# A change to a kernel

A Trainium2 kernel in raw Bass. Each change is traced through the code before it is run; then its result is given, and at the end why.

## The inputs

From the reference program:

~~~python
D_MODEL = 1024
BATCH = 1
SEQ = 512
DEPTH = 2
N_EVEN = (DEPTH + 1) // 2
N_ODD = DEPTH // 2
Q_BLOCK = 128
RMS_EPS = 1e-6
NEG_INF = -1e30
FOX_HEADS = 8
FOX_HEAD_DIM = 64
FOX_WIDTH = FOX_HEADS * FOX_HEAD_DIM
FORGET_BIAS_MEAN = 3.0
MLA_HEADS = 8
MLA_NOPE_DIM = 64
MLA_ROPE_DIM = 32
MLA_V_DIM = 64
MLA_Q_RANK = 384
MLA_KV_RANK = 256
ROPE_THETA = 10000.0
EVEN_IN_WIDTH = 3 * FOX_WIDTH + FOX_HEADS + MLA_Q_RANK + MLA_KV_RANK + MLA_ROPE_DIM
EVEN_MIX_WIDTH = FOX_WIDTH + MLA_HEADS * MLA_V_DIM
DIFF_HEADS = 8
DIFF_HEAD_DIM = 64
DIFF_V_DIM = 2 * DIFF_HEAD_DIM
ODD_IN_WIDTH = 4 * DIFF_HEADS * DIFF_HEAD_DIM + DIFF_HEADS * DIFF_V_DIM
ODD_MIX_WIDTH = DIFF_HEADS * DIFF_V_DIM
D_FF = 2816
CONV_WIDTH = 3
DEPTH_2 = 1
N_MIXERS = 2
DN_HEAD_DIM = 128
DN_HEADS = D_MODEL // DN_HEAD_DIM
DN_WIDTH = DN_HEADS * DN_HEAD_DIM
DN_CONV = 4
DN_CHUNK = 64
DN_IN = 4 * DN_WIDTH + 2 * DN_HEADS
SWA_HEAD_DIM = 64
SWA_HEADS = D_MODEL // SWA_HEAD_DIM
WINDOW = 128
def setup_inputs(seed=0):
    out = dict(first_inputs(seed))
    for name, value in second_inputs(seed + 1).items():
        if name != "x":
            out[name + "_2"] = value
    return out
def setup_inputs(seed=0):
    import zlib
    import numpy as np
    out = dict(_drawn_inputs(seed))
    spreads = {}
    factors = {'odd_lambda_k1': 2.72,
     'ffn_conv_b': 3.096,
     'norm_mix_2': 6.371,
     'norm_mlp_2': 18.443,
     'norm_final_2': 8.071,
     'dn_norm_w_2': 23.086}
    for name, (base, spread) in spreads.items():
        noise = np.random.default_rng([zlib.crc32(name.encode()), seed]).standard_normal(out[name].shape)
        drawn = base * np.exp(spread * noise) if base else spread * noise
        out[name] = jnp.asarray(drawn.astype(out[name].dtype))
    for name, factor in factors.items():
        out[name] = (out[name] * factor).astype(out[name].dtype)
    return out
~~~

## The kernel

This version passes the check below. Parts that the changes do not touch are left out, as marked.

~~~python
from contextlib import ExitStack
import numpy as np
import concourse.bass as bass
import concourse.mybir as mybir
F32 = mybir.dt.float32
F32R = mybir.dt.float32r
LOG_EXP = "natural_log_exp_and_others"
ACT = mybir.ActivationFunctionType
ALU = mybir.AluOpType
AX = mybir.AxisListType
P = 128
SEQ, DM = 512, 1024
# ... lines 13 to 19 left out
NEG = -1e30
# ... lines 21 to 31 left out
STREAMS += [("dn_qkv", 12, 2048), ("dn_z", 4, 2048), ("dn_out", 4, 2048)]
# ... lines 33 to 72 left out
    def tick(self, name, event=None, by=1):
        s = self.sem(name)
        self.count[name] += by
        if event is not None:
            assert self.open is not None or self.again or event not in self.found, event
            self.found.setdefault(event, (name, self.count[name], 0))
            if self.open is not None:
                self.open.append((event, self.count[name]))
        return s, by
    def at(self, event, i=None):
        if self.known is None:
            return self.sem("first_build"), 1
        name, value, stride = self.known[event]
        if i is None:
            return self.sem(name), value
        return self.sem(name), i * stride + value
# ... lines 89 to 99 left out
        before, self.open = dict(self.count), []
# ... lines 101 to 110 left out
def build(nc, dram, known):
    ctx = ExitStack()
    with ctx:
        ev = Events(nc, ctx, known)
        tick, at = ev.tick, ev.at
# ... lines 116 to 142 left out
        ident, ones, window = const[:, 0:P], const[:, P:2 * P], const[:, 2 * P:]
        eps = small[:, 60:61]
        rinv = dg[:].rearrange("p t n -> p (t n)")
# ... lines 146 to 164 left out
        qkv, S, dconst, tok, lt, dec, attnBlk, kTok = stage([
            ("qkv", [P, 24, SEQ]), ("S", [P, H, P]), ("dconst", [P, 784]), ("tok", [P, 24, 32]),
# ... lines 167 to 171 left out
        identD, maskD = sb("identD", [P, P], F32R), sb("maskD", [P, 64], F32R)
        kTok_at = base + 4 * (24 * SEQ + H * P + 784 + 24 * 32 + 6 * SEQ)
        wba, gate_sums = sb("wba", [P, 2 * P], F32, kTok_at), sb("gate_sums", [P, SEQ], F32, kTok_at + 4 * 2 * P)
        oH, oL = sb("oH", [P, KT, SEQ], F32R, base), sb("oL", [P, KT, SEQ], F32R, base + 4 * 16 * SEQ)
        wide_at = {"ffn0_up0": (10752, 18944), "ffn1_up0": (10752, 18944), "odd_in": (59456, 20480), "dn_qkv": (59456, 20480)}
        wide = {name: [sb(f"{name}_second{f}", [P, SLOT], F32R, base + at_) for f, at_ in enumerate(ats)] for name, ats in wide_at.items()}
        late_half = {name: [sb(f"{name}_late{f}", [P, SLOT // 2], F32R, base + at_) for f, at_ in enumerate((67648, 28672))]
                     for name in ("odd_in", "dn_qkv")}
        xT = ss
        prefix, chunk_mask, firsts, eye, pick = (dconst[:, 0:P], dconst[:, P:2 * P], dconst[:, 320:384], dconst[:, 704:768],
                                                 dconst[:, 768:784])
        merges = [dconst[:, 384 + 64 * m:448 + 64 * m] for m in range(5)]
# ... lines 184 to 191 left out
        bank = [ctx.enter_context(nc.psum_tensor(f"bank{b}", [P, 512], F32)) for b in range(8)]
# ... lines 193 to 257 left out
            return qkv[:, 16 + 2 * p + n // 4, P * (n % 4):P * (n % 4) + P]
        def four_values(p, f):
            return qkv[:, 16 + 2 * p + f, :].rearrange("p (n d) -> p n d", n=4)
        def quarters(p):
            return qkv[:, 4 * p:4 * p + 4, :].rearrange("p t (n a i) -> p (t n) a i", n=2, a=4)
        def outputs(p, f):
            return qkv[:, 4 * p + 2 * f:4 * p + 2 * f + 2, :].rearrange("p t (n c) -> p (t n) c", n=2)[:, :, 64:192]
        def home(l):
            w, j = l // 6, l % 6
            kind, e = j // 2, j % 2
            if kind == 2:
                return qkv[:, 16 + 2 * w:18 + 2 * w, :].rearrange("p t (n e i) -> p (t n) e i", n=4, e=2)[:, :, 1 - e]
            return quarters(w)[:, :, (1 + e, 3 * e)[kind]]
        def z_pair(p):
            return (qkv[:, 16:18, :], qkv[:, 18:20, :], y[:, 0:2, :], y[:, 2:4, :])[p]
        def z_tile(l):
            return z_pair(l // 2)[:, l % 2, :]
        def z_half(p, f):
            return z_pair(p)[:, :, 256 * f:256 * f + 256]
        def state_event(p, n, e):
            return f"scan.state{p}.{n - 1}.{e}"
        def conv_slot(l):
            return 8 * (l - 5)
        def first_tap(l):
            return {7: 3, 10: 2}[l] if l in (7, 10) else 1
        def tap_slots(l):
            return (10, 11, 12) if l == 4 else (4, 5, 6) if l == 7 else (first_tap(l) + 1, 4, 6)
# ... lines 285 to 290 stand in the diff
            return 204 + 3 * (n - 4) + f if p == 3 and n >= 4 else 184 + 5 * n + (0, 2, 4)[f] if p == 3 else 48 * p + 40 + 2 * (3 * n + f)
        def scans_at(t, f):
            return [(p, n) for p in range(4) for n in range(8) if scan_slot(p, n, f) == t]
        def halves_at(t, slots):
            return [(i // 2, i % 2) for i in range(8) if slots[i] == t]
        def o_half(buf, p, f):
            return buf[:, 2 * p:2 * p + 2, 256 * f:256 * f + 256]
        squared_at = [scan_slot(p, 4 * f + 3, 2) + (2 if (p, f) != (3, 1) else 1) for p in range(4) for f in range(2)]
        scaled_at = [168, 172, 178, 182, 194, 197, 213, 219]
        back_at = [170, 174, 182, 186, 198, 202, 214, 220]
        roots = [(slice(0, 16), 143, 154, (1, 1)), (slice(16, 24), 187, 190, (2, 1)),
                 (slice(24, 28), 207, 211, (3, 0)), (slice(28, 32), 217, 218, (3, 1))]
        out_begin = ([(u, tl, k) for u in range(2) for tl in range(2) for k in range(6)]
                     + [(u, tl, k) for u in range(2) for tl in range(2) for k in (6, 7)])
        def diff_slot(h, i):
            n = TT - 1 - i
            return ((45, 56, 68, 84, 116, 132, 163, 178)[h] + (3, 3, 4, 4, 4, 4, 3, 3)[h] * n)
        def value_slot(h, i):
            n = TT - 1 - i
            return max(diff_slot(h, i) + 10, 48 * (h // 2 + 1) + 2 + n)
        def diff_tiles(t, delay):
            return [(h, i) for h in range(H) for i in reversed(range(TT)) if diff_slot(h, i) + delay == t]
        def value_tiles(t):
            return [(h, i) for h in range(H) for i in reversed(range(TT)) if value_slot(h, i) == t]
        def heads_at(t, delay):
            return [h for h in range(H) if value_slot(h, 0) + delay == t]
        def head_of(u):
# ... lines 318 to 385 left out
        def _(pe):
# ... lines 387 to 579 left out
            def spread_tokens(b, col, blocks_=TT):
                for t in range(blocks_):
                    last = mm(bank[b][:, t * P:(t + 1) * P], stat[:, col + t:col + t + 1].to_broadcast([P, P]), ident,
# ... lines 583 to 631 left out
            def pair_turn(m):
                i = TT - 1 - m % 4
                for e in range(2):
# ... lines 635 to 639 left out
                    for j in range(i + 1):
                        last = nc.tensor.transpose(bank[4 + e][:, j * P:(j + 1) * P], pair_tile(e, i)[:, j * P:(j + 1) * P], ident)
# ... lines 642 to 774 left out
            def ffn(l):
                for g in range(2):
                    stream2(f"ffn{l}_up{g}", first=f"ffn_pre{l}" if g == 0 else None)
                    stream_down(f"ffn{l}_down{g}", FF_GROUPS[g], up=f"ffn{l}_up{g}",
                                post=(f"ffn_post{l}", ("odd_in", "dn_qkv")[l]) if g else None)
# ... lines 780 to 791 left out
            def diff_turn(h, i):
# ... lines 793 to 799 left out
                for j in range(i + 1):
                    last = nc.tensor.transpose(bank[4][:, j * P:(j + 1) * P], ptile(probO, h, 0, i)[:, j * P:(j + 1) * P], ident)
# ... lines 802 to 812 left out
            def diff_back(h):
# ... lines 814 to 818 left out
                for t in range(TT):
                    last = nc.tensor.transpose(bank[5][:, t * P:(t + 1) * P], sq[:, h % 2, t * P:(t + 1) * P], ident)
# ... lines 821 to 860 left out
                        pe.wait_ge(*at(f"diff.biased{H - 1}.0.1"))
                if k in (0, 6, 7):
                    pe.wait_ge(*at(f"diff.lo{max(5, k)}"))
                in_step("odd_out", u, tl, k, 2 * u + tl, dH, dL)
            last_units("odd_out", lambda u, tl, k, b: in_step("odd_out", u, tl, k, b, dH, dL), "mix_post1",
                       lambda k: (dH[:, k, :], dL[:, k, :]))
            ffn(1)
            def squares_summed(what, p, out):
                pe.wait_ge(*at(f"dn.{what}sq{p}"))
                for n in range(8):
                    for g in range(4):
                        o = P * (n % 4) + 32 * g
                        last = mm(out[quarter(g), n:n + 1], sq[:, n // 4, o:o + 32], ones[:, 0:1], start=True, stop=True)
                last.then_inc(*tick("dn_scalar_pe", f"dn.{what}sum{p}"))
            n0, t0 = UNIT0["dn_qkv"], TILE0["dn_qkv"]
            pe.wait_ge(w_split, n0 + 1)
            first_two_units("mix2", "ffn_post1", "ffn1_down1", "dn_qkv")
            def third(tl, k):
                if (tl, k) == (0, 3):
                    token_sums("mix2", "mix2.ss")
                if (tl, k) == (0, 6):
                    spread("mix2")
                if (tl, k) == (0, 7):
                    pe.wait_ge(*at("dn.wba"))
                    for kk in range(KT):
                        last = mm(bank[7][quarter(kk % 4), :], wba[:, 32 * kk:32 * kk + 32], x[:, kk, :], start=kk < 4, stop=kk >= 4,
                                  skip_group_check=True)
                    last.then_inc(*tick("dn_gate_pe", "dn.ba_rows"))
                if (tl, k) == (1, 5):
                    pe.wait_ge(*at("dn.ba_scaled"))
                    for n in range(8):
                        for g in range(4):
                            e, o = g // 2, 64 * n + 32 * (g % 2)
# ... lines 894 to 900 stand in the diff
                n, l = UNIT0[name] + u, 2 * u + tl
                if k == 0:
                    if tl == 0:
                        pe.wait_ge(w_split, n + 1)
                    if (name, u) == ("dn_qkv", 3):
                        pe.wait_ge(evac, t0 + tl + 1)
                    else:
                        pe.wait_ge(evac, TILE0[name] + l - 1)
                c = slice(k * 256 + tl * P, k * 256 + tl * P + P)
                last = three(bank[tl][:], (wH[n % 2][:, c], wL[n % 2][:, c]), (hH[:, k, :], hL[:, k, :]), k == 0, k == KT - 1)
# ... lines 911 to 916 stand in the diff
                    mm(bank[6][:, 96:128], chunk_mask, tok[:, 17, :], start=True, stop=True)
                    for e in range(2):
                        last = mm(bank[6][:, 256 + 32 * e:288 + 32 * e], chunk_mask[:, 64 * e:64 * e + 1].to_broadcast([P, P]),
                                  tok[:, 17, :], start=True, stop=True)
                    last.then_inc(*tick("dn_gate_pe", "dn.gc"))
                if t == 7:
                    pe.wait_ge(*at("dn.gc_copied"))
                    pe.wait_ge(*at("dn.lnss0"))
                    nc.tensor.transpose(bank[7][0:32, 0:P], tok[:, 1, :], ident).then_inc(*tick("dn_gate_pe", "dn.rows_turned"))
            def key_scalars(p, t):
                if p and t == 38:
                    pe.wait_ge(*at(f"dn.bv{p - 1}.1"))
                    pe.wait_ge(*at(f"dn.silu{6 * p + 1}"))
                    grams(p, 4, 0, f"dn.kk{p}")
            def grams(p, b, kind, event):
                for n in range(8):
                    for e in range(2):
                        last = mm(bank[b][part(e), chunk(n)], key(p, e, n), (key, query)[kind](p, e, n), start=True, stop=True)
                last.then_inc(*tick("dn_prep_pe", event))
            def small(b, left, right, event):
                for n in range(8):
                    for e in range(2):
                        last = mm(bank[b][part(e), chunk(n)], left[part(e), chunk(n)], right[part(e), chunk(n)], start=True, stop=True)
                last.then_inc(*tick("dn_prep_pe", event))
            def small_blocks(b, left, right, event, tiles=((0, 0), (1, 1), (2, 2), (3, 3))):
                for n in range(8):
                    for g, h in tiles:
                        i, j = (64 * n + 32 * (c % 2) for c in (h, g))
                        last = mm(bank[b][quarter(h), j:j + 32], left[quarter(g), i:i + 32], right[quarter(g), j:j + 32],
                                  start=True, stop=True)
                last.then_inc(*tick("dn_prep_pe", event))
            def to_tokens(p, f, kind, event):
                for n in range(4):
                    last = nc.tensor.transpose(bank[4][:, n * P:(n + 1) * P], (value if kind else keys)(p, 4 * f + n), ident)
                last.then_inc(*tick("dn_prep_pe", event))
            def prep(p, t):
                if t == 0:
                    if p == 0:
                        pe.wait_ge(evac, t0 + 6)
                        pe.wait_ge(*at("dn.rows"))
                        for n in range(8):
                            for e in range(2):
                                mm(bank[2][part(e), chunk(n)], ident[0:32, n:n + 1].to_broadcast([32, 64]), rowsG[:, part(e)],
                                   start=n == 0, stop=False, skip_group_check=True)
                        last = mm(blocks(bank[2][:]), identD[:], over_chunks(maskD[:]), start=False, stop=True, skip_group_check=True)
                        last.then_inc(*tick("dn_prep_pe", "dn.spread0"))
                        grams(p, 3, 0, f"dn.kk{p}")
                    else:
                        pe.wait_ge(*at(f"dn.y{p - 1}.5"))
                        pe.wait_ge(*at(f"dn.silu{6 * p + 3}"))
                        grams(p, 2, 1, f"dn.qk{p}")
                if t == 4 and p == 0:
                    pe.wait_ge(*at(f"dn.din{p}"))
# ... lines 970 to 976 stand in the diff
                            pe.wait_ge(*at(f"dn.attn{p}"))
                        if rnd < 5:
# ... lines 979 to 985 stand in the diff
                        elif rnd < 5:
                            small_blocks(3, dec, yT, f"dn.xx{p}.{rnd}")
                        else:
                            small_blocks(2, dec, yT, f"dn.xx{p}.{rnd}", ((1, 0), (3, 2)))
                if t == 10:
                    pe.wait_ge(*at(f"dn.qs{p}"))
                    to_tokens(p, 0, 0, f"dn.k{p}.0")
                if t == 14:
                    pe.wait_ge(*at(f"dn.kt{p}.0"))
                    to_tokens(p, 1, 0, f"dn.k{p}.1")
                if t == 18:
                    pe.wait_ge(*at(f"dn.kt{p}.1"))
                    pe.wait_ge(*at(f"dn.silu{6 * p + 5}"))
                    to_tokens(p, 0, 2, f"dn.v{p}.0")
                if t == 22:
                    pe.wait_ge(*at(f"dn.bv{p}.0"))
                    to_tokens(p, 1, 2, f"dn.v{p}.1")
            def scan_read(p, n):
                for e in range(2):
                    pe.wait_ge(*at(state_event(p, n, e)))
                    if e:
                        pe.wait_ge(*at(f"scan.o{p}.{n - 1}"))
                    mm(bank[5 + e][:, P * e:P * e + P], key_query(p, e, n), S[:, 2 * p + e, :], start=True, stop=True)\
                        .then_inc(*tick("scan_pe", f"scan.ws{p}.{n}.{e}"))
            def scan_solve(p, n):
                if n == 0:
# ... lines 1012 to 1033 left out
            def head_back(p, f):
# ... lines 1035 to 1037 left out
                for n in range(4):
                    last = nc.tensor.transpose(bank[4][:, n * P:(n + 1) * P], output(p, 4 * f + n), ident)
                last.then_inc(*tick("dn_back_pe", f"dn.back{p}.{f}"))
            for t in range(208 + len(out_begin)):
# ... lines 1042 to 1054 left out
                if t < 144:
                    dense("dn_qkv", 3 + t // 16, t % 16 // 8, t % 8)
# ... lines 1057 to 1074 left out
            def turned(t, ks):
                for kk in ks:
                    last = nc.tensor.transpose(bank[(5, 0)[t % 2] + kk // 4][:, kk % 4 * P:kk % 4 * P + P], y[:, kk, t * P:(t + 1) * P], ident)
# ... lines 1078 to 1128 left out
        def _(act):
            def a(out, in_, func, **kw):
                return nc.scalar.activation(out, in_, func, **kw)
# ... lines 1132 to 1161 left out
            def root(tag):
                act.wait_ge(*at(f"{tag}.sum{KT - 1}"))
                if tag in wide_sums:
                    inverse_root(rinv, bank[6][:], DM, f"{tag}.log", f"{tag}.kept")
# ... lines 1166 to 1228 left out
            def half_root(post, f):
# ... lines 1230 to 1234 left out
                inverse_root(rinv[:, token_half(f)], bank[5 + f][:, token_half(f)], DM, f"{post}.log{f}", f"{post}.inverse{f}")
# ... lines 1236 to 1453 left out
            def ffn(l):
                post_pre(("even_out", "odd_out")[l], False, f"mix_post{l}", f"ffn_pre{l}", f"ffn{l}_up0")
                for g in range(2):
# ... lines 1457 to 1473 left out
                    else:
                        normed_out(f"ffn{l}_down1", True, ("odd_in", "dn_qkv")[l])
# ... lines 1476 to 1505 left out
            hi_early("odd_in", 3)
            act.wait_ge(*at("lam.gain"))
            for t in range(40, 12 * 16 + 32):
                if t % 16 in (2, 3) and t < 12 * 16 + 16:
                    u = t // 16 + 1
                    hi_early(*(("odd_in", u) if u < 12 else ("odd_out", u - 12)), f=t % 16 - 2)
                if t == 12 * 16 + 15:
                    act.wait_ge(*at("diff.back6"))
                    hi_half(UNIT0["odd_out"] + 2, 0)
                for h, i in diff_tiles(t, 1):
                    diff_exp(h, i)
                for h, i in diff_tiles(t, 7):
                    diff_copy(h, i)
                for h in heads_at(t, 1):
                    diff_square(h)
                for h in heads_at(t, 3):
                    if h % 2:
                        diff_root(h // 2)
                for h in heads_at(t, 9):
                    if h % 2:
                        diff_hi(h - 1)
                for h in heads_at(t, 12):
                    if h % 2:
                        diff_hi(h)
            normed_out("odd_out", False, "ffn1_up0")
            ffn(1)
# ... lines 1532 to 1540 stand in the diff
                    act.wait_ge(*at(f"dn.silu{l - 2}"))
                a(y[:, l % 2, :], y[:, 2 + l % 2, :], ACT.Copy, scale=conv_col(3, l)).then_inc(*tick("dn_conv_act", f"dn.tap3.{l}"))
            def silu(l):
                act.wait_ge(*at(f"dn.tap0.{l}"))
                a(home(l), blocks(y[:, l % 2, :]), ACT.Silu).then_inc(*tick("dn_conv_act", f"dn.silu{l}"))
            def silu_z(l):
                evacuated("dn_z", l)
                a(z_tile(l), z_tile(l), ACT.Silu).then_inc(*tick("dn_z_act", f"dn.silu_z{l}"))
            def squares_of(what, p, kind, *clear):
                act.wait_ge(*at(f"dn.silu{6 * p + 2 * kind + 1}"))
                for event in clear:
                    act.wait_ge(*at(event))
                a(sq[:].rearrange("p a (n e i) -> p (a n) e i", n=4, e=2), quarters(p)[:, :, 1:3] if kind == 0 else quarters(p)[:, :, 0:4:3],
                  ACT.Square).then_inc(*tick("dn_sq_act", f"dn.{what}sq{p}"))
            def key_norm(p):
                act.wait_ge(*at(f"dn.ksum{p}"))
                a(lnss[:, p, :], lnss[:, p, :] if p else bank[7][:, 0:8], ACT.Ln, bias=eps)\
                    .then_inc(*tick("dn_scalar_act", f"dn.lnss{p}"))
            def key_exponents(p):
                act.wait_ge(*at(f"dn.exponents{p}"))
                for e in range(2):
                    last = a(key_size[part(1 - e), 8 * p:8 * p + 8], lnss[part(e), p, :], ACT.Exp, scale=0.5)
                last.then_inc(*tick("dn_scalar_act", f"dn.size{p}"))
                a(expo[:, p, 1, :], expo[:, p, 1, :], ACT.Exp).then_inc(*tick("dn_scalar_act", f"dn.expo{p}"))
            def softplus():
                act.wait_ge(*at("dn.z"))
                a(gates_abs, gates_raw, ACT.Abs).then_inc(*tick("dn_gate_act", "dn.abs"))
# ... lines 1568 to 1570 left out
                a(gates_abs, gates_abs, ACT.Exp, scale=-1.0).then_inc(*tick("dn_gate_act", "dn.expabs"))
                act.wait_ge(*at("dn.expabs"))
                a(gates_abs, gates_abs, ACT.Ln, bias=1.0).then_inc(*tick("dn_gate_act", "dn.ln"))
            def gates(t):
                if t == 5:
# ... lines 1576 to 1578 left out
                    last.then_inc(*tick("dn_gate_act", "dn.totals"))
                    a(tok[:, 2, :], tok[:, 1, :], ACT.Exp).then_inc(*tick("dn_gate_act", "dn.egc"))
# ... lines 1581 to 1599 left out
                    if t == 11 + 4 * f:
                        act.wait_ge(*at(f"dn.k{p}.{f}"))
                        a(kTok[:, p % 2, 4 * f:4 * f + 4, :], bank[4][:].rearrange("p (n d) -> p n d", n=4), ACT.Copy)\
                            .then_inc(*tick("dn_prep_act", f"dn.kt{p}.{f}"))
            def scan(p, n):
                if n == 0:
                    act.wait_ge(*at(f"dn.expo{p}"))
                act.wait_ge(*at(f"scan.v{p}.{n}"))
                if n < 7:
                    for e in range(2):
                        last = a(vBlk[part(e), e, :], bank[5][part(e), 2 * P:3 * P], ACT.Copy, scale=expo[part(e), p, 1, n:n + 1])
                    last.then_inc(*tick("scan_act", f"scan.vd{p}.{n}"))
                a(vNew[:], bank[5][:, 2 * P:3 * P], ACT.Copy).then_inc(*tick("scan_act", f"scan.vn{p}.{n}"))
            def scan_read(p, n):
                act.wait_ge(*at(f"scan.ws{p}.{n}.1"))
                for e in range(2):
                    rows = part(e)
                    a(output(p, n)[rows, :], bank[5 + e][rows, P * e:P * e + P], ACT.Copy, scale=tok[rows, 2, 8 * p + n:8 * p + n + 1])\
                        .then_inc(*tick("scan_act", f"scan.read{p}.{n}.{e}"))
            def o_squared(p, f):
                act.wait_ge(*at(f"scan.o{p}.{4 * f + 3}"))
                act.wait_ge(*at(f"dn.os2.{f}" if p == 3 else f"dn.qsum{p + 1}"))
                a(sq[:, f, :].rearrange("p (n d) -> p n d", n=4), outputs(p, f), ACT.Square).then_inc(*tick("dn_sq_act", f"dn.osq{p}.{f}"))
            def head_hi(p, f):
                act.wait_ge(*at(f"dn.gated{p}.{f}"))
                a(o_half(oH, p, f), z_half(p, f), ACT.Copy).then_inc(*tick("dn_back_act", f"dn.hi{p}.{f}"))
# ... lines 1626 to 1631 stand in the diff
            for l in (2, 3):
                tap3(l)
            silu(2)
            softplus()
            key_norm(0)
            tap3(4)
            silu(3)
            for t in range(208 + len(out_begin)):
                for p, n in scans_at(t, 0):
                    if n:
                        scan_read(p, n)
                for p, n in scans_at(t, 1):
                    scan(p, n)
                gates(t)
                if t == 10:
                    gate_rows_out()
                for p in range(1, 4):
                    if t == prep_slot(p - 1) + 8:
                        gate_rows_in(p)
                for p in range(4):
                    prep(p, t - prep_slot(p))
                for l in range(4, 24):
                    if t == conv_slot(l) + first_tap(l) and l > 4:
                        tap3(l)
                    if t == conv_slot(l) + (8 if l > 4 else 14):
                        silu(l)
# ... lines 1658 to 1678 left out
                if (t % 16 in (3, 5) and t < 192) or t in (196, 197, 209, 213):
                    u, f = t // 16 + 4, (t % 16 // 5 if t < 208 else t // 213)
                    hi_early(*(("dn_qkv", u) if u < 12 else ("dn_z", u - 12) if u < 16 else ("dn_out", u - 16)), f=f)
# ... lines 1682 to 1744 left out
        def _(dve):
# ... lines 1746 to 1763 left out
            def lo_next(name, i, s, per=2, last=False, early=0):
                if early == 4 and isinstance(i, int):
                    if ahead(name, i, s) is not None:
                        lo_early(name, ahead(name, i, s))
# ... lines 1768 to 1773 left out
            def inverse_kept(tag, name):
                if tag in ("mix_pre0", "mlp2"):
                    lo_early(name, 2)
                if tag in wide_sums:
                    dve.wait_ge(*at(f"{tag}.kept"))
                else:
                    dve.wait_ge(*at(f"{tag}.spread"))
                    chain(nc.vector.tensor_copy(rinv, bank[6][:]), "norm_dve", f"{tag}.kept")
# ... lines 1782 to 1784 left out
            def lo_early(name, u=1):
                n = UNIT0[name] + u
                lo(n, n % 2)
# ... lines 1788 to 1807 left out
            def post_pre(prev, down, post, tag, name):
                whole = slice(0, SEQ)
                n1 = UNIT0[name] + 1
                def scaled(k, cols, event):
                    return stt(y[:, k, cols], y[:, k, cols], v(post, k), rinv[:, cols], ALU.mult, ALU.mult)\
# ... lines 1813 to 1853 left out
                for n, k in enumerate(order):
                    if n == 0:
                        continue
                    if n == 4:
                        lo_early(name, 2)
# ... lines 1859 to 1972 left out
            def even_evict(l):
# ... lines 1974 to 1980 left out
                elif u in (1, 2, 4, 8):
                    g = (1, 2, 4, 8).index(u)
                    ins = stt((qF, kF)[tl][:, g, :], b[:], (0.125, 1.0)[tl], rinv, ALU.mult, ALU.mult)
                else:
                    ins = tt(misc[:] if l == 0 else cqRaw[:, {1: 0, 10: 1, 11: 2, 12: 3, 13: 4}[l], :], b[:], rinv, ALU.mult)
# ... lines 1986 to 2080 left out
            def ffn(l):
                post_pre(("even_out", "odd_out")[l], False, f"mix_post{l}", f"ffn_pre{l}", f"ffn{l}_up0")
                for g in range(2):
                    name = f"ffn{l}_up{g}"
                    early = 4 * (g == 0)
                    for i in ev.loop(dve, looped(name, 2), peel=peels(name) if early else 0):
                        for s in range(2):
# ... lines 2088 to 2091 left out
                            tt(gate, bank[b0][:], rinv, ALU.mult).then_inc(evac, 1)
# ... lines 2093 to 2099 left out
                            tt(mid, bank[b0 + 1][:], rinv, ALU.mult).then_inc(evac, 1)
# ... lines 2101 to 2109 left out
                    else:
                        normed_out(f"ffn{l}_down1", True, ("odd_in", "dn_qkv")[l])
                if l == 0:
                    post_pre("ffn0_down1", True, "ffn_post0", "mix_pre1", "odd_in")
                else:
                    post_pre("ffn1_down1", True, "ffn_post1", "mix2", "dn_qkv")
# ... lines 2116 to 2127 left out
            def odd_evict(l):
# ... lines 2129 to 2139 left out
                if tl == 0:
                    stt(qk[:, h % 2, 0, :], b[:], 0.125 * 2.0 ** (h + 1), rinv, ALU.mult, ALU.mult).then_inc(evac, 1)
                else:
                    tt(qk[:, h % 2, 1, :], b[:], rinv, ALU.mult).then_inc(evac, 1)
# ... lines 2144 to 2191 left out
            lo_early("odd_in", 3)
# ... lines 2193 to 2221 left out
            tt(w8, w8, v("mix2", 0, KT).unsqueeze(2).to_broadcast([P, KT, 32]), ALU.mult).then_inc(*tick("dn_gate_dve", "dn.wba"))
            def evicted(l):
                done("dn_qkv", l)
# ... lines 2225 to 2227 left out
                tt(y[:, 2 + l % 2, :], bank[b][:], rinv, ALU.mult).then_inc(evac, 1)
            def taps(ls):
                for tap in (2, 1, 0):
                    for l in ls:
                        d = 3 - tap
                        dve.wait_ge(*at(f"dn.tap{tap + 1}.{l}"))
                        stt(y[:, l % 2, d:], y[:, 2 + l % 2, 0:SEQ - d], conv_col(tap, l), y[:, l % 2, d:],
                            ALU.mult, ALU.add).then_inc(*tick("dn_conv_dve", f"dn.tap{tap}.{l}"))
            def evicted_z(l):
# ... lines 2237 to 2239 left out
                tt(z_tile(l), bank[l % 2][:], rinv, ALU.mult).then_inc(evac, 1)
            def tap(l, n):
                d = 3 - n
                dve.wait_ge(*at(f"dn.tap{n + 1}.{l}"))
                stt(y[:, l % 2, d:], y[:, 2 + l % 2, 0:SEQ - d], conv_col(n, l), y[:, l % 2, d:],
                    ALU.mult, ALU.add).then_inc(*tick("dn_conv_dve", f"dn.tap{n}.{l}"))
            def gate_inputs():
                dve.wait_ge(*at("dn.ba"))
                by8 = bank[6][:, 0:64].rearrange("p (n k) -> p k n", k=8)
                tt(gates_raw, by8, v("dt_bias", 0, 8).unsqueeze(2).to_broadcast([P, 8, 8]), ALU.add)\
                    .then_inc(*tick("dn_gate_dve", "dn.z"))
            def gate_logs():
                dve.wait_ge(*at("dn.z"))
                dve.wait_ge(*at("dn.ln"))
                chain(stt(gates_raw, gates_raw, 0.0, gates_abs, ALU.max, ALU.add), "dn_gate_dve", "dn.softplus")
                stt(gates_log, gates_raw, -1.0, coef.unsqueeze(2).to_broadcast([P, 8, 8]), ALU.mult, ALU.mult)\
                    .then_inc(*tick("dn_gate_dve", "dn.gates"))
            def gates(t):
                if t == 2:
                    dve.wait_ge(*at("dn.gates"))
                    dve.wait_ge(*at("dn.gc"))
                    chain(nc.vector.tensor_copy(tok[:, 1, :], bank[6][:, 64:96]), "dn_gate_dve", "dn.gc_copied")
                    quad = [tok[:, m, :].rearrange("p (q n) -> p q n", q=4) for m in (16, 1)]
                    chain(tt(base_k[:, :, 0, :], quad[1], quad[0], ALU.subtract), "dn_gate_dve", "dn.begun")
                    tt(base_k[:, :, 1, :], bank[6][:, 96:128].rearrange("p (q n) -> p q n", q=4), base_k[:, :, 0, :], ALU.subtract)\
                        .then_inc(*tick("dn_gate_dve", "dn.base"))
                    key_base(0)
                if t == 9:
# ... lines 2268 to 2270 left out
                    last.then_inc(*tick("dn_gate_dve", "dn.minus"))
                if t == 7:
                    dve.wait_ge(*at("dn.rows_turned"))
                    nc.vector.tensor_copy(rowsG[:], bank[7][0:32, 0:P]).then_inc(*tick("dn_gate_dve", "dn.rows"))
# ... lines 2275 to 2280 left out
                nc.vector.tensor_reduce(lnss[:, p, :], blocks(sq[:, 0, :]), AX.X, ALU.add).then_inc(*tick("dn_scalar_dve", f"dn.ksum{p}"))
            def key_base(p):
                dve.wait_ge(*at(f"dn.lnss{p}"))
                dve.wait_ge(*at("dn.base"))
                tt(shift[:, p, :], lnss[:, p, :], base_k[:, p, 0, :], ALU.add).then_inc(*tick("dn_scalar_dve", f"dn.shift{p}"))
                tt(expo[:, p, 1, :], base_k[:, p, 1, :], lnss[:, p, :], ALU.subtract).then_inc(*tick("dn_scalar_dve", f"dn.exponents{p}"))
            def prep(p, t):
                yp = yT
                if t == (-4 if p else 0):
                    dve.wait_ge(*at(f"dn.masked{p}" if p else "dn.spread0"))
                    dve.wait_ge(*at(f"dn.shift{p}"))
                    tt(blocks(dec[:]), blocks(gcB[:] if p else bank[2][:]), over_free(shift[:, p, :]), ALU.subtract)\
                        .then_inc(*tick("dn_prep_dve", f"dn.din{p}"))
                if t == (1 if p else 2):
                    dve.wait_ge(*at(f"dn.kk{p}"))
                    dve.wait_ge(*at(f"dn.dec{p}"))
                    chain(tt(lt[:], bank[4 if p else 3][:], dec[:], ALU.mult), "dn_prep_dve", f"dn.lt{p}")
                    chain(tt(blocks(yp), blocks(lt[:]), over_chunks(firsts), ALU.mult), "dn_prep_dve", f"dn.first{p}")
                    chain(tt(blocks(yp), over_chunks(eye), blocks(yp), ALU.subtract), "dn_prep_dve", f"dn.y{p}.0")
                    nc.vector.transpose(xT[:], yp).then_inc(*tick("dn_prep_dve", f"dn.x{p}.0"))
                if t == 4:
                    dve.wait_ge(*at(f"dn.qk{p}"))
                    for e in range(2):
                        last = tt(attnBlk[part(e), p % 2, :, part(e)], blocks(bank[2][part(e), :]), blocks(dec[part(e), :]), ALU.mult)
                    last.then_inc(*tick("dn_prep_dve", f"dn.attn{p}"))
                if t == 8:
                    dve.wait_ge(*at(f"dn.qsum{p}"))
# ... lines 2308 to 2318 stand in the diff
                            chain(tt(yp, yp, bank[3][:], ALU.subtract), "dn_prep_dve", f"dn.y{p}.{rnd}")
                            nc.vector.transpose(xT[:], yp).then_inc(*tick("dn_prep_dve", f"dn.x{p}.{rnd}"))
                            if rnd == 4:
                                for e in range(2):
                                    last = nc.vector.tensor_copy(yBlk[part(1 - e), p % 2, :, part(e)], blocks(yp[part(e), :]))
                                last.then_inc(*tick("dn_prep_dve", f"dn.most{p}"))
                        else:
                            dve.wait_ge(*at(f"dn.most{p}"))
                            for e in range(2):
                                last = ts(yBlk[quarter(2 - 2 * e), p % 2, :, 64 * e + 32:64 * e + 64], blocks(bank[2][quarter(2 * e), :])[:, :, 32:64],
                                          -1.0, None, ALU.mult)
                            last.then_inc(*tick("dn_prep_dve", f"dn.y{p}.{rnd}"))
                for f in range(2):
                    if t == 19 + 4 * f:
                        dve.wait_ge(*at(f"dn.v{p}.{f}"))
                        dve.wait_ge(*at(f"dn.size{p}"))
                        b4 = key_size[:, 8 * p + 4 * f:8 * p + 4 * f + 4].unsqueeze(2).to_broadcast([P, 4, P])
                        tt(four_values(p, f), bank[4][:].rearrange("p (n d) -> p n d", n=4), b4,
                           ALU.mult).then_inc(*tick("dn_prep_dve", f"dn.bv{p}.{f}"))
            def scan_right(p, n):
                if n == 1:
                    dve.wait_ge(*at("dn.minus"))
                for e in range(2):
                    dve.wait_ge(*at(f"scan.ws{p}.{n}.{e}"))
                    rows = part(1 - e)
                    last = stt(R[rows, :], bank[5 + e][rows, P * e:P * e + P], minus_egc[rows, p, n:n + 1], value(p, n)[rows, :], ALU.mult, ALU.add)
                last.then_inc(*tick("scan_dve", f"scan.r{p}.{n}"))
# ... lines 2346 to 2360 left out
                    stt(S[:, h, :], S[:, h, :], gl[:, h, n:n + 1], bank[7][:, P * e:P * e + P], ALU.mult, ALU.add)\
                        .then_inc(*tick("scan_dve", f"scan.state{p}.{n}.{e}"))
                dve.wait_ge(*at(f"scan.read{p}.{n}.1"))
                dve.wait_ge(*at(f"scan.at{p}.{n}"))
                tt(output(p, n), output(p, n), bank[6][:, 0:P], ALU.add).then_inc(*tick("scan_dve", f"scan.o{p}.{n}"))
            def o_summed(p, f):
                dve.wait_ge(*at(f"dn.osq{p}.{f}"))
                o = 8 * p + 4 * f
                nc.vector.tensor_reduce(o_sums[:, o:o + 4], sq[:, f, :].rearrange("p (n d) -> p n d", n=4), AX.X, ALU.add)\
                    .then_inc(*tick("dn_scalar_dve", f"dn.os{p}.{f}"))
            def o_scaled(p, f):
                o = 8 * p + 4 * f
                dve.wait_ge(*at(f"dn.inverse{max(p, 1)}.{f if p == 3 else 1}"))
                tt(outputs(p, f), outputs(p, f), o_inv[:, o:o + 4].unsqueeze(2).to_broadcast([P, 4, P]), ALU.mult)\
                    .then_inc(*tick("dn_back_dve", f"dn.scaled{p}.{f}"))
            def o_gated(p, f):
                dve.wait_ge(*at(f"dn.back{p}.{f}"))
                dve.wait_ge(*at(f"dn.silu_z{2 * p + 1}"))
                turned = bank[4][:].rearrange("p (n e i) -> p e n i", n=4, e=2)
                for e in range(2):
                    z = z_half(p, f)[:, e, :].rearrange("p (n i) -> p n i", n=4)
                    last = stt(z, turned[:, e], v("dn_norm"), z, ALU.mult, ALU.mult)
                last.then_inc(*tick("dn_back_dve", f"dn.gated{p}.{f}"))
            def head_lo(p, f):
                dve.wait_ge(*at(f"dn.hi{p}.{f}"))
                tt(o_half(oL, p, f), z_half(p, f), o_half(oH, p, f).bitcast(F32), ALU.subtract)\
# ... lines 2387 to 2403 stand in the diff
            gate_logs()
            for t in range(208 + len(out_begin)):
                for p, n in scans_at(t, 0):
                    if n:
                        scan_right(p, n)
                for p, n in scans_at(t, 2):
                    scan_state(p, n)
                gates(t)
                for p in range(4):
                    prep(p, t - prep_slot(p))
                for l in range(4, 24):
                    if t == conv_slot(l) and l > 4:
                        evicted(l)
                    for n, s in zip((2, 1, 0), tap_slots(l)):
                        if t == conv_slot(l) + s:
                            tap(l, n)
                for l in range(8):
                    if t == 152 + 8 * l:
                        evicted_z(l)
                for p in range(1, 4):
                    if t == 48 * p - 9:
                        key_sums(p)
                    if t == 48 * p - 7:
                        key_base(p)
                for p, f in halves_at(t - 1, squared_at):
                    o_summed(p, f)
# ... lines 2430 to 2441 left out
                if (t % 16 in (7, 9) and t < 208) or t in (213, 214):
                    u, f = t // 16 + 4, (t % 16 // 9 if t < 208 else t // 214)
                    n = UNIT0["dn_qkv"] + u
# ... lines 2445 to 2448 left out
            for i in ev.loop(dve, 2, peel=2):
                for a_ in range(4):
                    if i * 4 + a_ == 0:
                        lo_half(UNIT0["dn_out"] + 2, 1)
                    if i * 4 + a_ == 1:
                        lo_early("dn_out", 3)
                    if i * 4 + a_ == 6:
                        lo_early("dn_out", 4)
                    tile_out("dn_out", i, a_, "x1")
            lo_early("mlp_up0")
            inverse_kept("mlp2", "mlp_up0")
            for g in range(2):
                name = f"mlp_up{g}"
                for i in ev.loop(dve, looped(name, 2), peel=int(g == 0)):
                    for s in range(2):
                        lo_next(name, i, s, early=2 * (g == 0))
                        for tl in range(2):
                            c = 2 * s + tl
                            done(name, i * 4 + c)
                            tt(y[:, c, :], bank[c][:], rinv, ALU.mult).then_inc(evac, 1)
# ... lines 2469 to 2493 left out
            for l in range(4, 6):
                lo_early("mlp_down2", l - 3)
# ... lines 2496 to 2500 left out
            lo_early("mlp_down2", 3)
# ... lines 2502 to 2514 left out
        def _(pool):
# ... lines 2516 to 2535 left out
            pool.wait_ge(mm_done, TILE0["dn_qkv"] + 4)
# ... lines 2537 to 2541 left out
            for p in range(1, 4):
                pool.wait_ge(*at(f"dn.masked{p - 1}" if p > 1 else "dn.zero"))
                pool.wait_ge(*at(f"dn.rows_in{p}"))
                nc.gpsimd.tensor_tensor(blocks(gcB[:]), blocks(gcB[:]), over_chunks(maskD[:].bitcast(F32)), ALU.add)\
                    .then_inc(*tick("dn_mask_pool", f"dn.masked{p}"))
    return ev.found
def constants():
# ... lines 2549 to 2555 left out
    masks = [chunk & (i <= j), chunk, np.where(r <= c, 0.0, NEG), (r % 2 == 0) & (c == r + 1)]
    masks += [((r // b) % 2 == 1) & (c // b == r // b - 1) for b in (2, 4, 8, 16, 32)]
# ... lines 2558 to 2561 left out
    masks += [r == c, pick]
# ... lines 2563 to 2567 left out
    return {"const": const.astype(f), "dist": dist.astype(f), "rope": rope,
            "dconst": np.concatenate(masks, 1).astype(f)}
# ... lines 2570 to 2572 left out
def kernel(**inputs):
# ... lines 2574 to 2611 left out
    arrays["dn_qkv"], arrays["dn_z"] = units(w[:, :3072], 256)[order], units(w[:, 3072:4096], 256)
# ... lines 2613 to 2649 left out
~~~

## The check

Each version is built for the chip and then run in the instruction-level simulator with its race detector on. The run must end, and the outputs must be finite and agree with the reference within bounds. A version can fail by a data race, a semaphore race, a deadlock, NaN or inf, wrong values, a read of memory that it has not written, or a refusal by the build. The simulator fills memory that was never written with NaN and refuses most reads of bytes that still belong to an earlier tile.

## Change 1, to the kernel above

~~~diff
--- before.py
+++ after.py
@@ -285,6 +285,8 @@
         def conv_col(tap, l):
             w, j = l // 6, l % 6
             return v("dn_conv", 24 * tap + (8, 0, 16)[j // 2] + 2 * w + j % 2)
+        def merge_slot(p, rnd):
+            return 2 + 6 * rnd if p else 4 + 4 * rnd
         def prep_slot(p):
             return 48 * p + (12 if p == 0 else 0)
         def scan_slot(p, n, f):
@@ -894,7 +896,6 @@
                             last = mm(bank[6][quarter(g), 8 * n:8 * n + 8], gate_sums[:, o:o + 32], pick[:, 8 * e:8 * e + 8],
                                       start=True, stop=True)
                     last.then_inc(*tick("dn_gate_pe", "dn.ba"))
-                    squares_summed("k", 0, bank[7][:, 0:8])
             pe.wait_ge(w_split, n0 + 3)
             unit_tiles(0, KT, hH, hL, 4, within=third)
             def dense(name, u, tl, k):
@@ -911,6 +912,8 @@
                 if k == KT - 1:
                     last.then_inc(mm_done, 1)
             def gates(t):
+                if t == 2:
+                    squares_summed("k", 0, bank[7][:, 0:8])
                 if t == 4:
                     pe.wait_ge(*at("dn.gates"))
                     mm(bank[6][:, 64:96], prefix, tok[:, 17, :], start=True, stop=True)
@@ -970,7 +973,7 @@
                     pe.wait_ge(*at(f"dn.silu{6 * p + 3}"))
                     grams(p, 2, 1, f"dn.qk{p}")
                 for rnd in range(1, 6):
-                    if t == 4 + 4 * rnd:
+                    if t == merge_slot(p, rnd):
                         pe.wait_ge(*at(f"dn.x{p}.{rnd - 1}"))
                         if rnd == 1:
                             squares_summed("q", p, bank[4][:, 0:8])
@@ -979,7 +982,7 @@
                             small_blocks(2, lt, xT, f"dn.lx{p}.{rnd}")
                         else:
                             small_blocks(2, lt, xT, f"dn.lx{p}.{rnd}", ((0, 1), (2, 3)))
-                    if t == 6 + 4 * rnd:
+                    if t == merge_slot(p, rnd) + 2:
                         pe.wait_ge(*at(f"dn.t{p}.{rnd}"))
                         if (p, rnd) == (0, 1):
                             small(3, dec, yT, f"dn.xx{p}.{rnd}")
@@ -1532,9 +1535,6 @@
             act.dma_start(wba[:], dram["wba"]).then_inc(*tick("loaded_wba", "in.wba", 16))
             act.dma_start(dconst[:], dram["dconst"]).then_inc(*tick("loaded_dconst", "in.dconst", 16))
             post_pre("ffn1_down1", True, "ffn_post1", "mix2", "dn_qkv")
-            act.wait_ge(*at("in.dconst"))
-            a(identD[:], ident, ACT.Copy)
-            a(maskD[:], dconst[:, 256:320], ACT.Copy).then_inc(*tick("dn_gate_act", "dn.masks"))
             def tap3(l):
                 evacuated("dn_qkv", l)
                 if l >= 2:
@@ -1626,6 +1626,9 @@
             hi_early("dn_qkv", 3)
             for l in (0, 1):
                 tap3(l)
+            act.wait_ge(*at("in.dconst"))
+            a(identD[:], ident, ACT.Copy)
+            a(maskD[:], dconst[:, 256:320], ACT.Copy).then_inc(*tick("dn_gate_act", "dn.masks"))
             for l in (0, 1):
                 silu(l)
             squares_of("k", 0, 0)
@@ -2308,11 +2311,11 @@
                     ts(q_floor[:, 8 * p:8 * p + 8], bank[4][:, 0:8], EPS, EPS * P * P, ALU.add, ALU.mult)\
                         .then_inc(*tick("dn_prep_dve", f"dn.qs{p}"))
                 for rnd in range(1, 6):
-                    if t == 4 + 4 * rnd:
+                    if t == merge_slot(p, rnd):
                         dve.wait_ge(*at(f"dn.lx{p}.{rnd}"))
                         tt(blocks(dec[:]), blocks(bank[2][:]), over_chunks(merges[rnd - 1]), ALU.mult)\
                             .then_inc(*tick("dn_prep_dve", f"dn.t{p}.{rnd}"))
-                    if t == 6 + 4 * rnd:
+                    if t == merge_slot(p, rnd) + 2:
                         dve.wait_ge(*at(f"dn.xx{p}.{rnd}"))
                         dve.wait_ge(*at(f"dn.y{p}.{rnd - 1}"))
                         if rnd < 5:
@@ -2387,17 +2390,19 @@
                     .then_inc(*tick("dn_back_dve", f"dn.lo{p}.{f}"))
             for l in (0, 1):
                 evicted(l)
-            for n in (2, 1, 0):
+            lo_early("dn_qkv", 3)
+            for l in (0, 1):
+                tap(l, 2)
+            dve.wait_ge(*at("dn.ba_rows"))
+            tt(gate_sums[:], bank[7][:], rinv, ALU.mult).then_inc(*tick("dn_gate_dve", "dn.ba_scaled"))
+            for n in (1, 0):
                 for l in (0, 1):
                     tap(l, n)
             for l in (2, 3):
                 evicted(l)
-            dve.wait_ge(*at("dn.ba_rows"))
-            tt(gate_sums[:], bank[7][:], rinv, ALU.mult).then_inc(*tick("dn_gate_dve", "dn.ba_scaled"))
+            gate_inputs()
             for n in (2, 1, 0):
                 tap(2, n)
-            lo_early("dn_qkv", 3)
-            gate_inputs()
             for n in (2, 1, 0):
                 tap(3, n)
             evicted(4)
~~~

### Trace

1. Hunks, in order.
 - `merge_slot(p, rnd)` is new: 4+4·rnd for p=0, 2+6·rnd otherwise.
 - PE `third` loses `squares_summed("k", 0, bank[7][:, 0:8])`; PE `gates` gains it at t == 2 (bank 7, `sq`, `dn_scalar_pe`).
 - PE merge rounds: both halves use `merge_slot` (banks 2, 3, 4, `lt`, `dec`, `xT`, `yT`).
 - ACT: the wait on `in.dconst` and the two mask copies (`identD`, `maskD`) leave the place before `tap3` and come after `tap3(0)`, `tap3(1)`.
 - DVE merge rounds use `merge_slot`.
 - DVE prelude: `lo_early("dn_qkv", 3)` comes right after `evicted(0)`, `evicted(1)`; `gate_sums` comes after only `tap(0, 2)`, `tap(1, 2)`; `gate_inputs()` comes before `tap(2, n)`.

2. Merge slots by number. p=0: first halves at 8, 12, 16, 20, 24 and second at 10, 14, 18, 22, 26, the same as before. p≥1: first halves at 8, 14, 20, 26, 32 and second at 10, 16, 22, 28, 34. Does round 5 still finish before its users? `prep_slot(1)` is 48, so p=1 ends at 82, and its scan starts at `48 * p + 40` = 88. For p=3, 144+34 = 178 against a scan start of 184. Before the next pair, DVE rewrites `dec` at t = -4, which is 44 relative to this pair's start and after 34. PE `grams(p, 2, 1, ...)` writes bank 2 only after `at(f"dn.y{p - 1}.5")`. The order holds.

3. Bank 4 among the merge rounds: round 1 stays at t=8, so `squares_summed("q", p, bank[4][:, 0:8])` still comes before the DVE read that ticks `dn.qs{p}` at t=8, and `to_tokens` at t=10 waits on `dn.qs{p}`. Later token turns at 14, 18, 22 wait on `dn.kt` and `dn.bv`. At p≥1, t=14 now has round 2's first half on PE as well, but that half uses bank 2 and the turn uses bank 4. Both engines use one function for the slots, so each `dn.lx` and `dn.xx` wait meets its increment in the same slot, and each `dn.t` wait comes two slots after its increment. No cycle appears.

4. Moved key sums. At t=2 PE waits on `dn.ksq0`, which ACT ticks in `squares_of("k", 0, 0)` after `silu(1)`. Does PE block ACT before that? ACT there needs `tap3`, the masks and the DVE taps 0.0 and 1.0. Those need evictions of l=0..1, and DVE next needs `evicted(2)`, `evicted(3)` and `gate_inputs()`. The last waits on `dn.ba`, which PE gives at (1, 5), before t=2. `key_norm(0)` on ACT waits for `dn.ksum0` only after `softplus()`. No ring. Bank 7's old contents, the gate rows, were read under `dn.ba_scaled`, which PE waited on at (1, 5). Bank 7 is next written at t=7 after `dn.lnss0`. Closed.

5. `lo_early("dn_qkv", 3)` earlier. `lo` waits for the hi part presumably (its body is left out), and ACT's `hi_early("dn_qkv", 3)` stands before the `tap3` calls, so it does not depend on the moved DVE work. PE dense at t=0 waits `w_split` n0+4 and `evac` t0+1. Unit 2's split came earlier in `post_pre`, so the count stays in order.

6. The DVE reorder around `gate_sums`. `tap(0, 2)` waits `dn.tap3.0`, `tap(1, 2)` waits `dn.tap3.1`; then `dve.wait_ge(*at("dn.ba_rows"))`, given by PE at (0, 7). PE at (1, 5) waits `dn.ba_scaled`, so no deadlock. `gate_sums` is read by PE after that wait.

7. What went with the moved ACT wait? PE at (1, 5) reads two things: `gate_sums[:, o:o + 32]` and `pick[:, 8 * e:8 * e + 8]`. `pick` is `dconst[:, 768:784]`, written by `act.dma_start(dconst[:], dram["dconst"])` with completion event `in.dconst`. What orders that DMA before the matmul? The only wait PE has in that branch is `pe.wait_ge(*at("dn.ba_scaled"))`.
 - Before: ACT waited `in.dconst`, then ran `tap3(0)`. DVE's taps 0 and 1 waited on `dn.tap3.0` and `dn.tap3.1`, and `dn.ba_scaled` followed them. So DMA → ACT → DVE → PE was a chain.
 - After: ACT ticks `dn.tap3.0` and `dn.tap3.1` first and waits `in.dconst` afterwards. DVE's `tap(0, 2)` and `tap(1, 2)` therefore can pass with the DMA in flight, and so can `dn.ba_scaled`.

8. Does another path restore it? Within `third`, (0, 3) and (0, 6) serve the norm, and (0, 7) waits `dn.wba`. That event rests on the `wba` load, which has its own semaphore `loaded_wba`. Being issued on the same queue ahead of `dconst` says nothing of the later DMA, and the Trainium skill's DMA page states that only the full completion increment means that data has landed. `hi_early` and `lo_early` for unit 3 stand before the moved wait. The removed `squares_summed` wait on `dn.ksq0` came after these matmuls in the old code, so it was never the guard. A direct wait on `in.dconst` in the omitted DVE lines before `dn.wba` would close the path; those lines are not printed, and no printed DVE instruction before `gate_sums` uses `dconst`.

9. The other `dconst` readers. `prefix` and `chunk_mask` at PE t≥4 come after PE's t=2 wait on `dn.ksq0`, which ACT ticks after its `in.dconst` wait. `identD` and `maskD` in `prep(0, 0)` at loop slot 12 come after the same wait; an engine-attached tick on the later ACT square follows the copies in ACT's FIFO. DVE's `eye`, `firsts` and `merges` follow `dn.spread0`. Only `pick` is left bare.

10. Weighing. The slot change and the moved sums close. The certain-looking fault is the PE read of `pick` against the DMA write of `dconst`, which nothing printed orders any more. In simulated time the load may well have landed long before, so values may be right, but the race detector goes by ordering. The forecast is a data race on `dconst` between the load and the `dn.ba` matmuls, with the reservation that an unseen wait could close it.

Verdict before the run: it fails with a data race (chance of passing: 27 in 100).

### Result

The version failed with a data race.

~~~text
RaceCondition: Single-core race (core 0)
READ(dconst_97) without proper synchronization with prior op WRITE(dconst_97) that updates loaded_dconst to 16, but this READ only waited on loaded_dconst >= 0. The prior op is SDMA packets on HWDGE queue of Activation (qActDynamicHW) engines 0,1,2,3,4,5,6,7,8,9,10,11,12,13,14,15 (#10 on engine 0).
Prior Instruction I-12698 : ACT DMACopy out=[dt.float32@dconst_97_set:[[784, 128], [1, 784]]] in=[dt.float32@in_dconst_set:[[784, 128], [1, 784]]] queue=qActDynamicHW mode=Copy oob_is_err=True cce_op=AluOpType.bypass single_packet=False ant_dge_precooked=True  update:S[loaded_dconst]+=16
Current Instruction I-6568 :  PE Matmult wait:S[dn_gate_dve]>=2 out=[dt.float32@bank6_set:[[512, 32], [1, 8]]] in=[dt.float32@dconst_97_set+768:[[784, 128], [1, 8]], dt.float32@gate_sums_112_set:[[512, 128], [1, 32]]] start_tensor_calc=True stop_tensor_calc=True tile_size=(128, 32) tile_position=(0, 0) 
~~~

## Trying a fix

Step 7 found it. The Matmult waiting `dn_gate_dve` >= 2 is the `dn.ba` matmul after `dn.ba_scaled`; offset 768 is `pick`, and `loaded_dconst` reaches 16 only at `in.dconst`. PE needs that wait directly, leaving the moved mask copies where the change put them.

~~~diff
--- before.py
+++ after.py
@@ -890,4 +890,5 @@
                     last.then_inc(*tick("dn_gate_pe", "dn.ba_rows"))
                 if (tl, k) == (1, 5):
+                    pe.wait_ge(*at("in.dconst"))
                     pe.wait_ge(*at("dn.ba_scaled"))
                     for n in range(8):
~~~

PE now waits for all 16 of the load before its first printed read of `pick`, and its later reads of `prefix` and `chunk_mask` follow in the same queue. ACT issues the load before `post_pre`, so the new wait closes no printed ring, and it adds no increment. What remains is a second fault behind the first, in the moved key sums, the merge slots or left-out lines; none is visible. Chance of passing: 88 in 100.

The patched version passed the check.

The run confirms that PE's own wait on `in.dconst` removes the reported race and that neither a race nor a deadlock was hidden behind it; the patched version was not run on a chip. The patch cures the fault. The `dn.ba` matmuls, and with them DVE's `gate_inputs()`, hold for the load, while taps 2, 1 and 0 of l=0, 1 stay free of it. The mask copies stay where the change put them.

## Why change 1 failed

The rule is the Trainium skill's DMA page: only the full completion increment, 16 here, means that all the data has landed. Before the change PE inherited that wait from ACT: ACT waited on `in.dconst` before `tap3(0)` and `tap3(1)`, DVE's taps waited on those, and `dn.ba_scaled` followed. On a chip the read could take stale bytes of `dconst` if the load were late; nothing in the printed order rules that out.

The trace in hindsight. The forecast before the run was right. Steps 7 and 8 decided it: the cut chain, and "its own semaphore `loaded_wba`", which closed the detour through `dn.wba`. The result settles step 8's reservation about unseen waits: none protected I-6568.

Step 4 is incomplete: it leaves out that taps 1 and 0 for l=0, 1 now stand behind `gate_sums`, and so behind `dn.ba_rows`, which PE gives at (0, 7). Its conclusion of no ring survives, and the patched version ran to its end with the moved key sums in place.

Step 2's slots recount correctly: 32 and 34 for round 5, 82 against 88, 178 against 184. Step 5 rested on the left-out body of `lo` ("presumably") and on a `post_pre` that is printed only in part; the pass of the patched version agrees with it.

To carry over. When a wait on a load moves later on one engine, list every reader of the loaded tensor, on that engine and on the others, and check that each still reaches that load's full completion count through a wait of its own or an unbroken chain.
